# A change to a kernel

A Trainium2 kernel in Tile. Each change is traced through the code before it is run; then its result is given, and at the end why.

## The inputs

From the reference program:

~~~python
D_MODEL = 1024
BATCH = 1
SEQ = 1024
DEPTH = 2
N_A = max(1, DEPTH // 2)
N_B = DEPTH - N_A
D_RNN = 1280
RNN_BLOCKS = 10
RNN_BW = D_RNN // RNN_BLOCKS
CONV_WIDTH = 4
LRU_C = 8.0
N_HEADS = 8
QK_NOPE = 128
QK_ROPE = 64
V_DIM = 128
KV_RANK = 256
Q_RANK = 384
ROPE_THETA = 10000.0
Q_BLOCK = 128
ATTN_SCALE = (QK_NOPE + QK_ROPE) ** -0.5
EPS = 1e-6
kernel_name = "yoco_rglru_mla_hybrid"
_drawn_inputs = setup_inputs
def setup_inputs(seed: int = 0) -> dict:
    key = jax.random.key(seed)
    ks = jax.random.split(key, 24)
    f32 = jnp.float32
    nrm = lambda k, shape, fan_in: jax.random.normal(k, shape, f32) * (fan_in ** -0.5)
    gain = lambda k, shape: 1.0 + 0.02 * jax.random.normal(k, shape, f32)
    small = lambda k, shape: 0.01 * jax.random.normal(k, shape, f32)
    u = jax.random.uniform(ks[8], (N_A, D_RNN), f32, 0.9, 0.999)
    a0 = u ** (1.0 / LRU_C)
    lam = jnp.log(a0) - jnp.log1p(-a0)
    return {
        "x": jax.random.normal(ks[0], (BATCH, SEQ, D_MODEL), f32),
        "norm_a": gain(ks[1], (N_A, D_MODEL)),
        "w_in_a": nrm(ks[2], (N_A, D_MODEL, 2 * D_RNN), D_MODEL),
        "conv_w": nrm(ks[3], (N_A, CONV_WIDTH, D_RNN), CONV_WIDTH),
        "conv_b": small(ks[4], (N_A, D_RNN)),
        "w_rg": nrm(ks[5], (N_A, RNN_BLOCKS, RNN_BW, RNN_BW), RNN_BW),
        "b_rg": small(ks[6], (N_A, D_RNN)),
        "w_ig": nrm(ks[7], (N_A, RNN_BLOCKS, RNN_BW, RNN_BW), RNN_BW),
        "b_ig": small(ks[9], (N_A, D_RNN)),
        "lru_lambda": lam,
        "w_out_a": nrm(ks[10], (N_A, D_RNN, D_MODEL), D_RNN),
        "norm_kv": gain(ks[11], (D_MODEL,)),
        "w_dkv": nrm(ks[12], (D_MODEL, KV_RANK + QK_ROPE), D_MODEL),
        "kv_norm": gain(ks[13], (KV_RANK,)),
        "w_uk": nrm(ks[14], (KV_RANK, N_HEADS, QK_NOPE), KV_RANK),
        "w_uv": nrm(ks[15], (KV_RANK, N_HEADS, V_DIM), KV_RANK),
        "norm_b": gain(ks[16], (N_B, D_MODEL)),
        "w_in_b": nrm(ks[17], (N_B, D_MODEL, Q_RANK + N_HEADS * V_DIM), D_MODEL),
        "q_norm": gain(ks[18], (N_B, Q_RANK)),
        "w_uq": nrm(ks[19], (N_B, Q_RANK, N_HEADS, QK_NOPE + QK_ROPE), Q_RANK),
        "w_out_b": nrm(ks[20], (N_B, N_HEADS * V_DIM, D_MODEL), N_HEADS * V_DIM),
        "final_norm": gain(ks[21], (D_MODEL,)),
    }
def setup_inputs(seed=0):
    import zlib
    import numpy as np
    out = dict(_drawn_inputs(seed))
    spreads = {}
    factors = {'norm_a': 5.453,
     'b_rg': 8.0,
     'b_ig': 8.0,
     'norm_kv': 8.0,
     'kv_norm': 8.0,
     'norm_b': 8.0,
     'q_norm': 8.0,
     'final_norm': 2.748}
    for name, (base, spread) in spreads.items():
        noise = np.random.default_rng([zlib.crc32(name.encode()), seed]).standard_normal(out[name].shape)
        drawn = base * np.exp(spread * noise) if base else spread * noise
        out[name] = __import__('jax').numpy.asarray(drawn.astype(out[name].dtype))
    for name, factor in factors.items():
        out[name] = (out[name] * factor).astype(out[name].dtype)
    return out
~~~

## The kernel

This version passes the check below.

~~~python
from contextlib import ExitStack
import numpy as np
import concourse.bass as bass
import concourse.tile as tile
from concourse import mybir
from concourse.masks import make_identity
F32 = mybir.dt.float32
F32R = mybir.dt.float32r
AF = mybir.ActivationFunctionType
ALU = mybir.AluOpType
AX = mybir.AxisListType
PSUM = bass.MemoryType.PSUM
DRAM = bass.MemoryType.DRAM
S = 1024
D = 1024
NKT = 8
NCT = 10
NH = 8
EPS = 1e-6
SCALE = 192 ** -0.5
NEG = -1e30
P = 128
NPAGES = 36
NSPILL = 4
WPRI = 50
GSIG = 0
PEORD = 0
TLS = 0
DEPQ = "gpsimd"
LOOK = 2
FILL = (1, 1, 1, 1, 1, 1, 1, 1)
PVD = 2
TF = 2
HW = 512
NA, CW, CB, BR, BI, LAM, NKV, KVN, NB, QN, FN, NVEC = 0, 8, 48, 58, 68, 78, 88, 96, 98, 106, 109, 117
def trunk(tc, xT, wina, vecs, wgate, wouta, winc, wuk, wuv, wuq, wuqr, woutb, rope, outT, dbg=None):
    nc = tc.nc
    V, A, T, G = nc.vector, nc.scalar, nc.tensor, nc.gpsimd
    dbg = dbg or {}
    DQ = getattr(nc, DEPQ)
    es = ExitStack()
    if PEORD:
        es.enter_context(tc.manual_schedule(engines={mybir.EngineType.PE}))
    con = es.enter_context(tc.tile_pool(name="con", bufs=1))
    pgs = es.enter_context(tc.tile_pool(name="pgs", bufs=NPAGES))
    wp = es.enter_context(tc.tile_pool(name="wp", bufs=4))
    dp = es.enter_context(tc.tile_pool(name="dp", bufs=1, space=DRAM))
    uid = [0]
    def nm(s):
        uid[0] += 1
        return f"{s}_{uid[0]}"
    def page(dt=F32R):
        return pgs.tile([P, S], dt, tag="pg", name=nm("pg"))
    def f(ap):
        return ap.bitcast(F32)
    def hl(src, hi, lo):
        A.activation(out=hi, in_=src, func=AF.Copy)
        V.tensor_tensor(out=lo, in0=src, in1=f(hi), op=ALU.subtract)
    def wload(src, n, gain=None, tag="w", pool=wp, rb=2, hb=4, pri=True, cast=False):
        with tc.high_priority(offset=WPRI if pri else 0):
            raw = pool.tile([P, n], F32, tag=tag + "r", bufs=rb, name=nm("wr"))
            hi = pool.tile([P, n], F32R, tag=tag + "h", bufs=hb, name=nm("wh"))
            lo = pool.tile([P, n], F32R, tag=tag + "l", bufs=hb, name=nm("wl"))
            nc.sync.dma_start(out=raw, in_=src)
            if gain is not None:
                k = n // P
                r3 = raw.rearrange("p (k m) -> p k m", m=P)
                V.tensor_tensor(out=r3, in0=r3, in1=gain.unsqueeze(2).to_broadcast([P, k, P]), op=ALU.mult)
            if cast:
                G.dma_start(out=hi, in_=src)
                V.tensor_tensor(out=lo, in0=raw, in1=f(hi), op=ALU.subtract)
            else:
                hl(raw, hi, lo)
        return hi, lo
    def wtile(src, nk, gain=None, step=4, cast=False):
        ks = []
        for k0 in range(0, nk, step):
            k1 = min(nk, k0 + step)
            hi, lo = wload(src[:, k0 * P:k1 * P], (k1 - k0) * P, None if gain is None else gain[:, k0:k1], cast=cast)
            for k in range(k1 - k0):
                ks.append((hi[:, k * P:(k + 1) * P], lo[:, k * P:(k + 1) * P]))
        return ks
    def mm3(ps, w, r, first, last):
        T.matmul(out=ps, lhsT=w[0], rhs=r[0], start=first, stop=False)
        T.matmul(out=ps, lhsT=w[0], rhs=r[1], start=False, stop=False)
        T.matmul(out=ps, lhsT=w[1], rhs=r[0], start=False, stop=last)
    def mmt(ps, ws, rs, sl, first=True, last=True):
        n = len(ws)
        for k in range(n):
            mm3(ps, ws[k], (rs[k][0][:, sl], rs[k][1][:, sl]), first and k == 0, last and k == n - 1)
    def hs(h):
        return slice(h * HW, (h + 1) * HW)
    vec = con.tile([P, NVEC], F32, name="vec")
    nc.sync.dma_start(out=vec, in_=vecs)
    tiny = con.tile([P, 1], F32, name="tiny")
    V.memset(tiny, 1e-30)
    onesd = con.tile([P, P], F32, name="onesd")
    V.memset(onesd, 1.0)
    def rstd(acc_half, out, ps, inv, y, u):
        T.matmul(out=ps, lhsT=onesd, rhs=acc_half, start=True, stop=True)
        A.activation(out=y, in_=ps, func=AF.Abs_reciprocal_sqrt, scale=inv)
        V.tensor_tensor(out=u, in0=y, in1=y, op=ALU.mult)
        V.scalar_tensor_tensor(out=u, in0=ps, scalar=inv, in1=u, op0=ALU.mult, op1=ALU.mult)
        V.scalar_tensor_tensor(out=out, in0=u, scalar=-3.0, in1=y, op0=ALU.add, op1=ALU.mult)
    def sumsq(acc, sq, first, n):
        if first:
            V.scalar_tensor_tensor(out=acc, in0=acc, scalar=EPS * n / P, in1=sq, op0=ALU.add, op1=ALU.add)
        else:
            V.tensor_tensor(out=acc, in0=acc, in1=sq, op=ALU.add)
    def byr(out, src, r):
        V.scalar_tensor_tensor(out=out, in0=src, scalar=-0.5, in1=r, op0=ALU.mult, op1=ALU.mult)
    ident = con.tile([P, P], F32, name="ident")
    make_identity(nc, ident)
    mask = con.tile([P, P], F32, name="mask")
    G.memset(mask, 0.0)
    G.affine_select(out=mask, in_=mask, compare_op=ALU.is_ge, fill=NEG, base=0, pattern=[[-1, P]], channel_multiplier=1)
    pr_ = ExitStack()
    rbp = pr_.enter_context(tc.tile_pool(name="rbp", bufs=1))
    pa = ExitStack()
    ta = pa.enter_context(tc.tile_pool(name="ta", bufs=2))
    pp = ExitStack()
    psp = pp.enter_context(tc.tile_pool(name="psp", bufs=8, space=PSUM))
    def tt(dt=F32):
        return ta.tile([P, HW], dt, tag="t", bufs=14, name=nm("t"))
    def pst():
        return psp.tile([P, HW], F32, tag="ps", name=nm("ps"))
    spc = con.tile([P, 2, NCT], F32, name="spc")
    lam = vec[:, LAM:LAM + NCT]
    def softplus():
        tl_ = [con.tile([P, NCT], F32, name=f"sp{i}") for i in range(5)]
        ti = con.tile([P, NCT], mybir.dt.int32, name="spi")
        y, n, fr, p_, q = tl_
        V.tensor_scalar(out=y, in0=lam, scalar1=-1.0, scalar2=None, op0=ALU.mult)
        V.tensor_tensor(out=y, in0=y, in1=lam, op=ALU.min)
        V.tensor_scalar(out=y, in0=y, scalar1=-87.0, scalar2=None, op0=ALU.max)
        V.tensor_scalar(out=n, in0=y, scalar1=1.4426950408889634, scalar2=None, op0=ALU.mult)
        V.tensor_copy(out=ti, in_=n)
        V.tensor_copy(out=n, in_=ti)
        V.scalar_tensor_tensor(out=fr, in0=n, scalar=-0.693359375, in1=y, op0=ALU.mult, op1=ALU.add)
        V.scalar_tensor_tensor(out=fr, in0=n, scalar=2.12194440e-4, in1=fr, op0=ALU.mult, op1=ALU.add)
        c = 1.0
        cs = []
        for k in range(1, 13):
            c /= k
            cs.append(c)
        V.tensor_scalar(out=p_, in0=fr, scalar1=cs[-1], scalar2=None, op0=ALU.mult)
        for k in range(len(cs) - 2, -1, -1):
            V.scalar_tensor_tensor(out=p_, in0=p_, scalar=cs[k], in1=fr, op0=ALU.add, op1=ALU.mult)
        V.tensor_scalar(out=n, in0=n, scalar1=127.0, scalar2=8388608.0, op0=ALU.add, op1=ALU.mult)
        V.tensor_copy(out=ti, in_=n)
        V.scalar_tensor_tensor(out=y, in0=p_, scalar=1.0, in1=ti.bitcast(F32), op0=ALU.add, op1=ALU.mult)
        V.tensor_scalar(out=n, in0=y, scalar1=2.0, scalar2=None, op0=ALU.add)
        V.reciprocal(out=fr, in_=n)
        V.tensor_tensor(out=fr, in0=fr, in1=y, op=ALU.mult)
        V.tensor_tensor(out=q, in0=fr, in1=fr, op=ALU.mult)
        V.tensor_scalar(out=p_, in0=q, scalar1=1.0 / 19, scalar2=None, op0=ALU.mult)
        for k in (17, 15, 13, 11, 9, 7, 5, 3):
            V.scalar_tensor_tensor(out=p_, in0=p_, scalar=1.0 / k, in1=q, op0=ALU.add, op1=ALU.mult)
        V.scalar_tensor_tensor(out=p_, in0=p_, scalar=1.0, in1=fr, op0=ALU.add, op1=ALU.mult)
        V.tensor_scalar(out=n, in0=lam, scalar1=-1.0, scalar2=0.0, op0=ALU.mult, op1=ALU.max)
        V.scalar_tensor_tensor(out=n, in0=p_, scalar=2.0, in1=n, op0=ALU.mult, op1=ALU.add)
        for i, s in enumerate((-8.0, 8.0)):
            V.tensor_scalar(out=spc[:, i, :], in0=n, scalar1=s, scalar2=None, op0=ALU.mult)
    accp = rbp.tile([P, S], F32, tag="rb", bufs=1, name="accp")
    wx, wg, xs, xrs = [], [], [], []
    def xload(k):
        xr = page(F32)
        nc.sync.dma_start(out=xr, in_=xT[:, k, :])
        xrs.append(xr)
    def xsplit(k):
        g = vec[:, NA + k:NA + k + 1]
        xh, xl = page(), page()
        A.activation(out=xh, in_=xrs[k], func=AF.Copy, scale=g)
        V.scalar_tensor_tensor(out=xl, in0=xrs[k], scalar=g, in1=f(xh), op0=ALU.mult, op1=ALU.subtract)
        xs.append((xh, xl))
    def wpart(src, k0):
        hi, lo = wload(src[:, k0 * P:(k0 + 4) * P], 4 * P, pri=False)
        return [(hi[:, k * P:(k + 1) * P], lo[:, k * P:(k + 1) * P]) for k in range(4)]
    warm = pst()
    for i in range(14):
        T.matmul(out=warm[:, 0:P], lhsT=onesd, rhs=onesd, start=True, stop=True)
    xload(0)
    wx += wpart(wina[0], 0)
    xsplit(0)
    xload(1)
    wg += wpart(wina[NCT], 0)
    xsplit(1)
    for k in range(2, NKT):
        xload(k)
    for k in range(2, 4):
        xsplit(k)
    wx += wpart(wina[0], 4)
    wg += wpart(wina[NCT], 4)
    for k in range(4, NKT):
        xsplit(k)
    ps0 = [pst() for _ in range(4)]
    for k in range(NKT):
        for i in range(4):
            mm3(ps0[i], (wx, wg)[i // 2][k], (xs[k][0][:, hs(i % 2)], xs[k][1][:, hs(i % 2)]), k == 0, k == NKT - 1)
    for k in range(NKT):
        if k == 0:
            A.activation(out=accp, in_=xrs[k], func=AF.Square)
        else:
            A.activation(out=xrs[k], in_=xrs[k], func=AF.Square)
            sumsq(accp, xrs[k], k == 1, D)
    rb = accp
    for h in range(2):
        t1, t2 = tt(), tt()
        rstd(accp[:, hs(h)], rb[:, hs(h)], pst(), 1.0 / D, t1, t2)
    softplus()
    ys = []
    def conv(ct, ps):
        cwv = [vec[:, CW + NCT * j + ct:CW + NCT * j + ct + 1] for j in range(4)]
        cbv = vec[:, CB + ct:CB + ct + 1]
        xcs = []
        xb_prev = None
        for h in range(2):
            xb = ta.tile([P, 3 + HW], F32, tag="xb", name=nm("xb"))
            if h == 0:
                V.memset(xb[:, 0:3], 0.0)
            else:
                V.tensor_copy(out=xb[:, 0:3], in_=xb_prev[:, HW:HW + 3])
            byr(xb[:, 3:], ps[h], rb[:, hs(h)])
            xb_prev = xb
            xc = tt()
            A.activation(out=xc, in_=xb[:, 3:], func=AF.Identity, scale=cwv[3], bias=cbv)
            for j in (2, 1, 0):
                V.scalar_tensor_tensor(out=xc, in0=xb[:, j:j + HW], scalar=cwv[j], in1=xc, op0=ALU.mult, op1=ALU.add)
            xch = tt(F32R)
            xcl = tt(F32R)
            hl(xc, xch, xcl)
            xcs.append((xc, xch, xcl))
        return xcs
    def gates_a(ct, wg, pgs_):
        gt = page(F32)
        for h in range(2):
            if pgs_ is None:
                pg = pst()
                mmt(pg, wg, xs, hs(h))
            else:
                pg = pgs_[h]
            gf = gt[:, hs(h)]
            byr(gf, pg, rb[:, hs(h)])
            if GSIG:
                sg = tt()
                A.activation(out=sg, in_=gf, func=AF.Sigmoid)
                V.tensor_tensor(out=gf, in0=gf, in1=sg, op=ALU.mult)
            else:
                A.activation(out=gf, in_=gf, func=AF.Silu)
        return gt
    def rgig(ct, ws, xcs):
        rgh, rgl = ws
        st = []
        for h in range(2):
            xc, xch, xcl = xcs[h]
            pr, pi = pst(), pst()
            mm3(pr, (rgh[:, 0:P], rgl[:, 0:P]), (xch, xcl), True, True)
            mm3(pi, (rgh[:, P:], rgl[:, P:]), (xch, xcl), True, True)
            thr, thi = tt(), tt()
            A.activation(out=thr, in_=pr, func=AF.Sigmoid, bias=vec[:, BR + ct:BR + ct + 1])
            A.activation(out=thi, in_=pi, func=AF.Sigmoid, bias=vec[:, BI + ct:BI + ct + 1])
            V.tensor_tensor(out=xc, in0=xc, in1=thi, op=ALU.mult)
            st.append((xc, thr))
        return st
    def tail(ct, st, gt):
        av = []
        for h in range(2):
            xc, thr = st[h]
            th, a_ = tt(), tt()
            A.activation(out=th, in_=thr, func=AF.Tanh, scale=spc[:, 1, ct:ct + 1])
            A.activation(out=a_, in_=thr, func=AF.Exp, scale=spc[:, 0, ct:ct + 1])
            A.activation(out=thr, in_=a_, func=AF.Square)
            V.scalar_tensor_tensor(out=thr, in0=thr, scalar=1.0, in1=th, op0=ALU.add, op1=ALU.mult)
            av.append(a_)
        yh, yl = page(), page()
        for h in range(2):
            b_, thr = st[h]
            A.activation(out=thr, in_=thr, func=AF.Sqrt, bias=tiny)
            V.tensor_tensor(out=b_, in0=b_, in1=thr, op=ALU.mult)
            V.tensor_tensor_scan(out=b_, data0=av[h], data1=b_, initial=0.0 if h == 0 else st[0][0][:, HW - 1:HW],
                                 op0=ALU.mult, op1=ALU.add)
            gf = gt[:, hs(h)]
            V.tensor_tensor(out=gf, in0=gf, in1=b_, op=ALU.mult)
            hl(gf, yh[:, hs(h)], yl[:, hs(h)])
        ys.append((yh, yl))
    prev = None
    for ct in range(NCT):
        ps = ps0[:2] if ct == 0 else psn
        ws = wload(wgate[ct], 2 * P, tag="s", pool=ta, rb=1, hb=1, cast=True)
        if ct + 1 < NCT:
            wx = wtile(wina[ct + 1], NKT, cast=True)
        else:
            wo = wtile(wouta[0], NCT)
        xcs = conv(ct, ps)
        gt = gates_a(ct, wg, None if ct else ps0[2:])
        if prev is not None:
            tail(*prev)
        if ct + 1 < NCT:
            wg = wtile(wina[NCT + ct + 1], NKT, cast=True)
            psn = [pst(), pst()]
            for h in range(2):
                mmt(psn[h], wx, xs, hs(h))
            prev = (ct, rgig(ct, ws, xcs), gt)
    pso = [pst(), pst()]
    for h in range(2):
        mmt(pso[h], wo[:8], ys, hs(h), last=False)
    tail(ct, rgig(ct, ws, xcs), gt)
    if 'y' in dbg:
        for ct in range(NCT):
            nc.sync.dma_start(out=dbg['y'][ct, 0], in_=f(ys[ct][0]))
            nc.sync.dma_start(out=dbg['y'][ct, 1], in_=f(ys[ct][1]))
    gkv, gb = vec[:, NKV:NKV + NKT], vec[:, NB:NB + NKT]
    order = [(winc[m], NKT, gkv if m < 3 else gb) for m in range(6 + NH)]
    wq_ = []
    def wnext():
        if order:
            wq_.append(wtile(*order.pop(0)))
        return wq_.pop(0)
    x1d = dp.tile([NKT, P, S], F32, name="x1d")
    xs1 = [(page(), page()) for _ in range(NKT)]
    acc1 = rbp.tile([P, S], F32, tag="rb", bufs=1, name="acc1")
    def out_a(dt, h, po):
        xr = ta.tile([P, HW], F32, tag="xb", name=nm("xr"))
        nc.sync.dma_start(out=xr, in_=xT[:, dt, hs(h)])
        x1 = tt()
        V.tensor_tensor(out=x1, in0=po, in1=xr, op=ALU.add)
        hl(x1, xs1[dt][0][:, hs(h)], xs1[dt][1][:, hs(h)])
        DQ.dma_start(out=x1d[dt, :, hs(h)], in_=x1)
        if dt == 0:
            A.activation(out=acc1[:, hs(h)], in_=x1, func=AF.Square)
        else:
            sq = tt()
            A.activation(out=sq, in_=x1, func=AF.Square)
            sumsq(acc1[:, hs(h)], sq, dt == 1, D)
    w1 = wtile(wouta[1], NCT)
    ps1 = [pst(), pst()]
    for h in range(2):
        mmt(ps1[h], w1[:8], ys, hs(h), last=False)
    for dt, w, pp_ in ((0, wo, pso), (1, w1, ps1)):
        for h in range(2):
            mmt(pp_[h], w[8:], ys[8:], hs(h), first=False)
            out_a(dt, h, pp_[h])
    for dt in range(2, NKT):
        w = wtile(wouta[dt], NCT)
        if dt + 1 == NKT:
            wq_.append(wtile(*order.pop(0)))
        for h in range(2):
            po = pst()
            mmt(po, w, ys, hs(h))
            out_a(dt, h, po)
    if 'x1' in dbg:
        for k in range(NKT):
            nc.sync.dma_start(out=dbg['x1'][k, 0], in_=f(xs1[k][0]))
            nc.sync.dma_start(out=dbg['x1'][k, 1], in_=f(xs1[k][1]))
    pa.close()
    pc = ExitStack()
    tcp = pc.enter_context(tc.tile_pool(name="tcp", bufs=2, reuse_waits="tile"))
    cs = tcp.tile([P, S], F32, name="cs", bufs=1)
    sn = tcp.tile([P, S], F32, name="sn", bufs=1)
    nc.sync.dma_start(out=cs, in_=rope[0])
    nc.sync.dma_start(out=sn, in_=rope[1])
    def lowrank(n):
        return ([(page(), page()) for _ in range(n)], [page(F32) for _ in range(n)],
                [tcp.tile([P, HW], F32, tag=f"acc{h}", name=nm("acc"), bufs=1) for h in range(2)])
    def raw_in(st, j, h, ps):
        _, ts, acc = st
        t = ts[j][:, hs(h)]
        byr(t, ps, r1[:, hs(h)])
        if j == 0:
            A.activation(out=acc[h], in_=t, func=AF.Square)
        else:
            sq = tcp.tile([P, HW], F32, tag="t1", name=nm("sq"))
            A.activation(out=sq, in_=t, func=AF.Square)
            sumsq(acc[h], sq, j == 1, P * len(ts))
    def normed(st, gcol, fac):
        out, ts, acc = st
        n = len(ts)
        gs = tcp.tile([P, n], F32, tag="gs", name=nm("gs"))
        V.tensor_scalar(out=gs, in0=vec[:, gcol:gcol + n], scalar1=-0.5 * fac, scalar2=None, op0=ALU.mult)
        for h in range(2):
            t1 = tcp.tile([P, HW], F32, tag="t1", name=nm("t1"))
            t2 = tcp.tile([P, HW], F32, tag="t2", name=nm("t2"))
            rstd(acc[h], acc[h], pst(), 1.0 / (P * n), t1, t2)
            for j in range(n):
                t = ts[j][:, hs(h)]
                V.scalar_tensor_tensor(out=t, in0=t, scalar=gs[:, j:j + 1], in1=acc[h], op0=ALU.mult, op1=ALU.mult)
                hl(t, out[j][0][:, hs(h)], out[j][1][:, hs(h)])
        return out
    r1 = acc1
    skv = lowrank(2)
    pk = [[pst(), pst()] for _ in range(2)]
    for j in range(2):
        w = wnext()
        if j == 0:
            for h in range(2):
                mmt(pk[j][h], w[:7], xs1, hs(h), last=False)
            for h in range(2):
                mmt(pk[j][h], w[7:], xs1[7:], hs(h), first=False)
        else:
            for h in range(2):
                mmt(pk[j][h], w, xs1, hs(h))
    for h in range(2):
        t1 = tcp.tile([P, HW], F32, tag="t1", name=nm("t1"))
        t2 = tcp.tile([P, HW], F32, tag="t2", name=nm("t2"))
        rstd(acc1[:, hs(h)], r1[:, hs(h)], pst(), 1.0 / D, t1, t2)
    for j in range(2):
        for h in range(2):
            raw_in(skv, j, h, pk[j][h])
    sgn = con.tile([P, 1], F32, name="sgn")
    for j in range(4):
        V.memset(sgn[32 * j:32 * j + 32, :], -1.0 if j % 2 == 0 else 1.0)
    w = wnext()
    R1, R2 = page(), page()
    for h in range(2):
        ps = pst()
        mmt(ps, w, xs1, hs(h))
        ta_ = tcp.tile([P, HW], F32, tag="ka", name=nm("ka"))
        tb_ = tcp.tile([P, HW], F32, tag="kb", name=nm("kb"))
        byr(ta_, ps, r1[:, hs(h)])
        for j in range(4):
            i = j ^ 1
            DQ.dma_start(out=tb_[32 * j:32 * j + 32, :], in_=ta_[32 * i:32 * i + 32, :])
        V.tensor_tensor(out=ta_, in0=ta_, in1=cs[:, hs(h)], op=ALU.mult)
        V.scalar_tensor_tensor(out=tb_, in0=tb_, scalar=sgn, in1=sn[:, hs(h)], op0=ALU.mult, op1=ALU.mult)
        V.tensor_tensor(out=ta_, in0=ta_, in1=tb_, op=ALU.add)
        hl(ta_, R1[:, hs(h)], R2[:, hs(h)])
    ckv = normed(skv, KVN, 1.0)
    sq_ = lowrank(3)
    for j in range(3):
        w = wnext()
        for h in range(2):
            ps = pst()
            mmt(ps, w, xs1, hs(h))
            raw_in(sq_, j, h, ps)
    gd = dp.tile([NH, P, S], F32, name="gd")
    def gate_b(j):
        w = wnext()
        gt = page(F32)
        for h in range(2):
            ps = pst()
            mmt(ps, w, xs1, hs(h))
            g = gt[:, hs(h)]
            byr(g, ps, r1[:, hs(h)])
            t = tcp.tile([P, HW], F32, tag="t1", name=nm("tg"))
            A.activation(out=t, in_=g, func=AF.Sigmoid)
            V.tensor_tensor(out=g, in0=g, in1=t, op=ALU.mult)
        DQ.dma_start(out=gd[j], in_=gt)
    gate_b(0)
    cq = normed(sq_, QN, SCALE)
    gate_b(1)
    qsd = dp.tile([4, 2 * P, S], F32, name="qsd")
    for g in range(2):
        wa, wb = wtile(wuqr[2 * g], 3), wtile(wuqr[2 * g + 1], 3)
        for h in range(2):
            pA, pB = pst(), pst()
            mmt(pA, wa, cq, hs(h))
            mmt(pB, wb, cq, hs(h))
            for c, (o1, o2, op) in enumerate(((cs, sn, ALU.subtract), (sn, cs, ALU.add))):
                t1 = tcp.tile([P, HW], F32, tag="t1", name=nm("t1"))
                t2 = tcp.tile([P, HW], F32, tag="t2", name=nm("t2"))
                V.tensor_tensor(out=t1, in0=pA, in1=o1[:, hs(h)], op=ALU.mult)
                V.tensor_tensor(out=t2, in0=pB, in1=o2[:, hs(h)], op=ALU.mult)
                V.tensor_tensor(out=t1, in0=t1, in1=t2, op=op)
                th = tcp.tile([P, HW], F32R, tag="th", name=nm("th"))
                tl = tcp.tile([P, HW], F32R, tag="tl", name=nm("tl"))
                hl(t1, th, tl)
                DQ.dma_start(out=qsd[c, g * P:(g + 1) * P, hs(h)], in_=f(th))
                DQ.dma_start(out=qsd[2 + c, g * P:(g + 1) * P, hs(h)], in_=f(tl))
    for j in range(2, NH):
        gate_b(j)
    pc.close()
    pr_.close()
    pp.close()
    pt = ExitStack()
    tp = pt.enter_context(tc.tile_pool(name="tp", bufs=2, reuse_waits="tile"))
    pss = pt.enter_context(tc.tile_pool(name="pss", bufs=2, space=PSUM, reuse_waits="tile"))
    def pm():
        return pss.tile([P, HW], F32, tag="pm", bufs=4, name=nm("pm"))
    vt = {}
    def kqv(hd):
        wk, wq = wtile(wuk[hd], 2), wtile(wuq[hd], 3)
        k, q = (page(), page()), (page(), page())
        qs = tp.tile([P, S], F32R, tag="qs", name=nm("qs"))
        for c in range(4):
            nc.sync.dma_start(out=f(qs[32 * c:32 * c + 32, :]), in_=qsd[c, 32 * hd:32 * hd + 32, :])
        def proj(w, src, dst, h):
            ps = pm()
            mmt(ps, w, src, hs(h))
            hl(ps, dst[0][:, hs(h)], dst[1][:, hs(h)])
        work = [lambda a=a, h=h: proj(*a, h) for a in ((wq, cq, q), (wk, ckv, k)) for h in range(2)]
        if hd % 2 == 0:
            uh, ul = wload(wuv[hd // 2], 512)
            v = [(page(), page()) for _ in range(2)]
            vt[hd // 2] = v
            def vals(sp):
                ps = pm()
                for sb in range(2):
                    o = ps[:, sb * 256:(sb + 1) * 256]
                    c0 = (sp * 2 + sb) * P
                    for kt in range(2):
                        ch, cl = ckv[kt][0][:, c0:c0 + P], ckv[kt][1][:, c0:c0 + P]
                        u = slice(kt * 256, (kt + 1) * 256)
                        T.matmul(out=o, lhsT=ch, rhs=uh[:, u], start=kt == 0, stop=False)
                        T.matmul(out=o, lhsT=ch, rhs=ul[:, u], start=False, stop=False)
                        T.matmul(out=o, lhsT=cl, rhs=uh[:, u], start=False, stop=kt == 1)
                t = v[sp // 2]
                sl = slice((sp % 2) * HW, (sp % 2 + 1) * HW)
                hl(ps, t[0][:, sl], t[1][:, sl])
            work += [lambda sp=sp: vals(sp) for sp in range(4)]
        return (k, q, qs), work
    def scores(hd, qb, k, q, qs):
        nk = (qb + 1) * P
        ps = pss.tile([P, S], F32, tag="s", name=nm("s"))
        ql = slice(qb * P, nk)
        o = P if nk == 5 * P else 0
        sc = ps[:, o:o + nk]
        for c0, c1 in ((0, min(nk, HW - o)), (HW - o, nk)):
            if c0 >= c1:
                continue
            c = slice(c0, c1)
            T.matmul(out=sc[:, c], lhsT=q[0][:, ql], rhs=k[0][:, c], start=True, stop=False)
            T.matmul(out=sc[:, c], lhsT=q[0][:, ql], rhs=k[1][:, c], start=False, stop=False)
            T.matmul(out=sc[:, c], lhsT=q[1][:, ql], rhs=k[0][:, c], start=False, stop=False)
            T.matmul(out=sc[:, c], lhsT=qs[:, ql], rhs=R1[:, c], start=False, stop=False)
            T.matmul(out=sc[:, c], lhsT=qs[:, ql], rhs=R2[:, c], start=False, stop=True)
        V.tensor_tensor(out=sc[:, ql], in0=sc[:, ql], in1=mask, op=ALU.add)
        m = tp.tile([P, 1], F32, tag="m", bufs=4, name=nm("m"))
        V.tensor_reduce(out=m, in_=sc, axis=AX.X, op=ALU.max, negate=True)
        p_ = page(F32)
        l = tp.tile([P, 1], F32, tag="l", bufs=4, name=nm("l"))
        A.activation(out=p_[:, 0:nk], in_=sc, func=AF.Exp, bias=m, accum_out=l)
        V.reciprocal(out=l, in_=l)
        V.tensor_scalar(out=p_[:, 0:nk], in0=p_[:, 0:nk], scalar1=l, scalar2=None, op0=ALU.mult)
        return p_
    def transposes(qb, p_, pts):
        for b0 in range(0, qb + 1, 4):
            b1 = min(qb + 1, b0 + 4)
            ps = pm()
            for b in range(b0, b1):
                T.transpose(out=ps[:, (b - b0) * P:(b - b0 + 1) * P], in_=p_[:, b * P:(b + 1) * P], identity=ident)
            th, tl = pts[b0 // 4]
            c = (qb % 4) * P
            src = ps[:, 0:(b1 - b0) * P].rearrange("p (k q) -> p k q", q=P)
            hl(src, th[:, 0:b1 - b0, c:c + P], tl[:, 0:b1 - b0, c:c + P])
    def pv(hd, g, pts):
        ps = pm()
        v = vt[hd // 2]
        nb = 4 * (g + 1)
        for b in range(nb):
            c = slice(max(0, b - 4 * g) * P, HW)
            vs = slice((b % 4) * 256 + (hd % 2) * P, (b % 4) * 256 + (hd % 2) * P + P)
            vh, vl = v[b // 4][0][:, vs], v[b // 4][1][:, vs]
            th, tl = pts[b // 4][0][:, b % 4, c], pts[b // 4][1][:, b % 4, c]
            T.matmul(out=ps[:, c], lhsT=vh, rhs=th, start=b == 0, stop=False)
            T.matmul(out=ps[:, c], lhsT=vh, rhs=tl, start=False, stop=False)
            T.matmul(out=ps[:, c], lhsT=vl, rhs=th, start=False, stop=b == nb - 1)
        y = gates[hd][:, hs(g)]
        V.tensor_tensor(out=y, in0=ps, in1=y, op=ALU.mult)
        if hd < NSPILL and g == 1:
            DQ.dma_start(out=gd[hd], in_=gates[hd])
    gates = []
    ysb = [None] * NH
    def ysplit(hd):
        if hd < NSPILL:
            gates[hd] = page(F32)
            nc.sync.dma_start(out=gates[hd], in_=gd[hd])
        yh, yl = page(), page()
        for h in range(2):
            hl(gates[hd][:, hs(h)], yh[:, hs(h)], yl[:, hs(h)])
        ysb[hd] = (yh, yl)
    heads, work = {}, []
    heads[0], work = kqv(0)
    for wk in work:
        wk()
    work = []
    items = [(hd, qb) for hd in range(NH) for qb in range(8)]
    pend = {}
    pts = {}
    late = []
    for i in range(LOOK):
        pend[items[i]] = scores(*items[i], *heads[0])
    for i, (hd, qb) in enumerate(items):
        if qb == 0:
            gt = page(F32)
            nc.sync.dma_start(out=gt, in_=gd[hd])
            gates.append(gt)
            if hd + 1 < NH:
                heads[hd + 1], work = kqv(hd + 1)
        if i + LOOK < len(items):
            nh = items[i + LOOK]
            if nh[1] == 0:
                while work:
                    work.pop(0)()
            pend[nh] = scores(*nh, *heads[nh[0]])
        for _ in range(FILL[qb]):
            if work:
                work.pop(0)()
        g = qb // 4
        if qb % 4 == 0:
            pts[hd, g] = [tuple(tp.tile([P, 4, HW], F32R, tag=f"pt{i}", name=nm("pt")) for i in range(2)) for _ in range(g + 1)]
        transposes(qb, pend.pop((hd, qb)), pts[hd, g])
        if qb % 4 == 3:
            late.append((i, hd, g, pts.pop((hd, g))))
        if late and i - late[0][0] >= PVD:
            pv(*late.pop(0)[1:])
        if hd == NH - 1 and qb < NH - 1:
            ysplit(qb)
    while late:
        pv(*late.pop(0)[1:])
    if 'y2' in dbg:
        for j in range(NH):
            nc.sync.dma_start(out=dbg['y2'][j], in_=gates[j] if j >= NSPILL else gd[j])
    ysplit(NH - 1)
    wob = []
    for dt in range(NKT):
        wh, wl = page(), page()
        for c in range(2):
            raw = wp.tile([P, HW], F32, tag="wr", bufs=2, name=nm("wr"))
            nc.sync.dma_start(out=raw, in_=woutb[dt, :, hs(c)])
            hl(raw, wh[:, hs(c)], wl[:, hs(c)])
        wob.append([(wh[:, k * P:(k + 1) * P], wl[:, k * P:(k + 1) * P]) for k in range(NKT)])
    pt.close()
    pd = ExitStack()
    td = pd.enter_context(tc.tile_pool(name="td", bufs=2, reuse_waits="tile"))
    psd = pd.enter_context(tc.tile_pool(name="psd", bufs=8, space=PSUM, reuse_waits="tile"))
    fn = td.tile([P, NKT], F32, name="fn", bufs=1)
    V.tensor_scalar(out=fn, in0=vec[:, FN:FN + NKT], scalar1=-0.5, scalar2=None, op0=ALU.mult)
    for c0, n in ((0, 512), (512, 256), (768, 256)):
        c = slice(c0, c0 + n)
        x2s = []
        acc = td.tile([P, n], F32, tag="acc", name=nm("acc"))
        for dt in range(NKT):
            po = psd.tile([P, HW], F32, tag="ps", name=nm("po"))[:, 0:n]
            mmt(po, wob[dt], ysb, c)
            x2 = td.tile([P, n], F32, tag="x2", name=nm("x2"), bufs=10)
            nc.sync.dma_start(out=x2, in_=x1d[dt, :, c])
            V.tensor_tensor(out=x2, in0=po, in1=x2, op=ALU.add)
            if dt == 0:
                A.activation(out=acc, in_=x2, func=AF.Square)
            else:
                sq = td.tile([P, n], F32, tag="sq", name=nm("sq"))
                A.activation(out=sq, in_=x2, func=AF.Square)
                sumsq(acc, sq, dt == 1, D)
            x2s.append(x2)
        t1 = td.tile([P, n], F32, tag="t1", name=nm("t1"))
        t2 = td.tile([P, n], F32, tag="t2", name=nm("t2"))
        rstd(acc, acc, psd.tile([P, HW], F32, tag="ps", name=nm("po"))[:, 0:n], 1.0 / D, t1, t2)
        for dt in range(NKT):
            V.scalar_tensor_tensor(out=x2s[dt], in0=x2s[dt], scalar=fn[:, dt:dt + 1], in1=acc, op0=ALU.mult, op1=ALU.mult)
            nc.sync.dma_start(out=outT[dt, :, c], in_=x2s[dt])
    pd.close()
    es.close()
def layouts(i):
    a = {k: np.asarray(v) for k, v in i.items()}
    c = np.ascontiguousarray
    def tiles(w, mt):
        k, m = w.shape
        return c(w.reshape(k // P, P, m // mt, mt).transpose(2, 1, 0, 3).reshape(m // mt, P, -1))
    def cols(v):
        return v.reshape(-1, P).T
    o = {}
    o["xT"] = c(a["x"][0].T.reshape(NKT, P, S).transpose(1, 0, 2))
    o["wina"] = tiles(a["w_in_a"][0], P)
    vec = [cols(a["norm_a"][0])] + [cols(a["conv_w"][0][j]) for j in range(4)]
    vec += [cols(a[n][0]) for n in ("conv_b", "b_rg", "b_ig", "lru_lambda")]
    vec += [cols(a["norm_kv"]), cols(a["kv_norm"]), cols(a["norm_b"][0]), cols(a["q_norm"][0]), cols(a["final_norm"])]
    o["vecs"] = c(np.concatenate(vec, axis=1))
    o["wgate"] = c(np.concatenate([a["w_rg"][0], a["w_ig"][0]], axis=2))
    o["wouta"] = tiles(a["w_out_a"][0], P)
    dkv, inb = a["w_dkv"], a["w_in_b"][0]
    o["winc"] = tiles(np.concatenate([dkv, dkv[:, 256:], inb], axis=1), P)
    o["wuk"] = tiles(a["w_uk"].reshape(256, -1), P)
    o["wuv"] = tiles(a["w_uv"].reshape(256, -1), 256)
    uq = a["w_uq"][0]
    o["wuq"] = tiles(c(uq[:, :, :128]).reshape(384, -1), P)
    r = uq[:, :, 128:].reshape(384, 2, 4, 2, 32).transpose(0, 1, 3, 2, 4)
    o["wuqr"] = tiles(c(r).reshape(384, 512), P)
    o["woutb"] = tiles(a["w_out_b"][0], P)
    inv = (10000.0 ** (-np.arange(0, 64, 2) / 64.0)).astype(np.float32)
    ang = np.arange(S, dtype=np.float32)[None, :] * np.tile(inv, 4)[:, None]
    o["rope"] = c(np.stack([np.cos(ang), np.sin(ang)]).astype(np.float32))
    return o
def kernel(**inputs):
    import concourse.bacc as _bacc
    from concourse.bass_utils import run_bass_kernel_spmd as _run
    arrays = layouts(inputs)
    nc = _bacc.Bacc("TRN2", target_bir_lowering=False, num_devices=1)
    args = [nc.dram_tensor(n, v.shape, mybir.dt.from_np(v.dtype), kind="ExternalInput").ap() for n, v in arrays.items()]
    out = nc.dram_tensor("outT", (NKT, P, S), F32, kind="ExternalOutput").ap()
    with tile.TileContext(nc, schedule_with_timeline_sim=bool(TLS)) as tc:
        trunk(tc, *args, out)
    r = _run(nc, [arrays], core_ids=[0])
    y = r.results[0]["outT"].reshape(D, S)
    return np.ascontiguousarray(y.T)[None]
~~~

## The check

Each version is built for the chip and then run in the instruction-level simulator with its race detector on. The run must end, and the outputs must be finite and agree with the reference within bounds. A version can fail by a data race, a semaphore race, a deadlock, NaN or inf, wrong values, a read of memory that it has not written, or a refusal by the build. The simulator fills memory that was never written with NaN and refuses most reads of bytes that still belong to an earlier tile. Tile gives a tile its slot at its first write; tiles of one tag take their slots in the order in which the code first writes them, while other ready work may be reordered; a deadlock over slots is found when the kernel is built. The race detector takes semaphore waits and drains, with what follows from them, as order. Queue order serves between TensorE's matmuls and transposes, except in the row-tile case below; on another engine it does not order a compute instruction's write after an earlier compute instruction's read, whatever the distance. It also counts as data races, when nothing orders them, two engines on one PSUM bank and 32-partition quadrant, reads included; two matmuls from different row tiles of one tiling mode into one bank and quadrant; and two Pool instructions in which different Q7 cores both read or both write the same 16 partitions, the cores being counted from each operand's start partition. A wait on an engine's compute instruction covers its earlier compute instructions. Most reads of SBUF or PSUM bytes last written under another tensor's name are refused, padding included.

## Change 1, to the kernel above

~~~diff
--- before.py
+++ after.py
@@ -24,12 +24,14 @@
 NSPILL = 4
 WPRI = 50
 GSIG = 0
+WOUT_AT = (0, 2, 4)
+DPART = ((0, 0, 2), (0, 2, 4), (0, 4, 6), (1, 0, 2), (1, 2, 4), (1, 4, 6))
 PEORD = 0
 TLS = 0
 DEPQ = "gpsimd"
 LOOK = 2
 FILL = (1, 1, 1, 1, 1, 1, 1, 1)
-PVD = 2
+PVD = 1
 TF = 2
 HW = 512
 NA, CW, CB, BR, BI, LAM, NKV, KVN, NB, QN, FN, NVEC = 0, 8, 48, 58, 68, 78, 88, 96, 98, 106, 109, 117
@@ -96,8 +98,15 @@
     V.memset(tiny, 1e-30)
     onesd = con.tile([P, P], F32, name="onesd")
     V.memset(onesd, 1.0)
-    def rstd(acc_half, out, ps, inv, y, u):
-        T.matmul(out=ps, lhsT=onesd, rhs=acc_half, start=True, stop=True)
+    onesr = con.tile([P, P], F32R, name="onesr")
+    V.tensor_copy(out=onesr, in_=onesd)
+    def rstd(acc_half, out, ps, inv, y, u, parts=None):
+        if parts is None:
+            T.matmul(out=ps, lhsT=onesd, rhs=acc_half, start=True, stop=True)
+        else:
+            hl(acc_half, *parts)
+            T.matmul(out=ps, lhsT=onesr, rhs=parts[0], start=True, stop=False)
+            T.matmul(out=ps, lhsT=onesr, rhs=parts[1], start=False, stop=True)
         A.activation(out=y, in_=ps, func=AF.Abs_reciprocal_sqrt, scale=inv)
         V.tensor_tensor(out=u, in0=y, in1=y, op=ALU.mult)
         V.scalar_tensor_tensor(out=u, in0=ps, scalar=inv, in1=u, op0=ALU.mult, op1=ALU.mult)
@@ -359,6 +368,8 @@
     sn = tcp.tile([P, S], F32, name="sn", bufs=1)
     nc.sync.dma_start(out=cs, in_=rope[0])
     nc.sync.dma_start(out=sn, in_=rope[1])
+    def parts2():
+        return [tcp.tile([P, HW], F32R, tag=t, name=nm(t)) for t in ("th", "tl")]
     def lowrank(n):
         return ([(page(), page()) for _ in range(n)], [page(F32) for _ in range(n)],
                 [tcp.tile([P, HW], F32, tag=f"acc{h}", name=nm("acc"), bufs=1) for h in range(2)])
@@ -380,7 +391,7 @@
         for h in range(2):
             t1 = tcp.tile([P, HW], F32, tag="t1", name=nm("t1"))
             t2 = tcp.tile([P, HW], F32, tag="t2", name=nm("t2"))
-            rstd(acc[h], acc[h], pst(), 1.0 / (P * n), t1, t2)
+            rstd(acc[h], acc[h], pst(), 1.0 / (P * n), t1, t2, parts2())
             for j in range(n):
                 t = ts[j][:, hs(h)]
                 V.scalar_tensor_tensor(out=t, in0=t, scalar=gs[:, j:j + 1], in1=acc[h], op0=ALU.mult, op1=ALU.mult)
@@ -402,7 +413,7 @@
     for h in range(2):
         t1 = tcp.tile([P, HW], F32, tag="t1", name=nm("t1"))
         t2 = tcp.tile([P, HW], F32, tag="t2", name=nm("t2"))
-        rstd(acc1[:, hs(h)], r1[:, hs(h)], pst(), 1.0 / D, t1, t2)
+        rstd(acc1[:, hs(h)], r1[:, hs(h)], pst(), 1.0 / D, t1, t2, parts2())
     for j in range(2):
         for h in range(2):
             raw_in(skv, j, h, pk[j][h])
@@ -473,7 +484,7 @@
     pp.close()
     pt = ExitStack()
     tp = pt.enter_context(tc.tile_pool(name="tp", bufs=2, reuse_waits="tile"))
-    pss = pt.enter_context(tc.tile_pool(name="pss", bufs=2, space=PSUM, reuse_waits="tile"))
+    pss = es.enter_context(tc.tile_pool(name="pss", bufs=2, space=PSUM, reuse_waits="tile"))
     def pm():
         return pss.tile([P, HW], F32, tag="pm", bufs=4, name=nm("pm"))
     vt = {}
@@ -556,18 +567,34 @@
             T.matmul(out=ps[:, c], lhsT=vl, rhs=th, start=False, stop=b == nb - 1)
         y = gates[hd][:, hs(g)]
         V.tensor_tensor(out=y, in0=ps, in1=y, op=ALU.mult)
+        if g == 0:
+            ysb[hd] = (page(), page())
+        hl(y, ysb[hd][0][:, hs(g)], ysb[hd][1][:, hs(g)])
         if hd < NSPILL and g == 1:
-            DQ.dma_start(out=gd[hd], in_=gates[hd])
+            for i in range(2):
+                DQ.dma_start(out=ysd[hd, i], in_=f(ysb[hd][i]))
     gates = []
     ysb = [None] * NH
-    def ysplit(hd):
-        if hd < NSPILL:
-            gates[hd] = page(F32)
-            nc.sync.dma_start(out=gates[hd], in_=gd[hd])
-        yh, yl = page(), page()
-        for h in range(2):
-            hl(gates[hd][:, hs(h)], yh[:, hs(h)], yl[:, hs(h)])
-        ysb[hd] = (yh, yl)
+    ysd = dp.tile([NSPILL, 2, P, S], F32, name="ysd")
+    def yload(hd):
+        ysb[hd] = (page(), page())
+        for i in range(2):
+            nc.sync.dma_start(out=f(ysb[hd][i]), in_=ysd[hd, i])
+    wob = []
+    def wout(dt):
+        w = (page(), page())
+        for c in range(2):
+            raw = wp.tile([P, HW], F32, tag="wr", bufs=2, name=nm("wr"))
+            nc.sync.dma_start(out=raw, in_=woutb[dt, :, hs(c)])
+            if c == 0:
+                G.dma_start(out=w[0], in_=woutb[dt])
+            V.tensor_tensor(out=w[1][:, hs(c)], in0=raw, in1=f(w[0][:, hs(c)]), op=ALU.subtract)
+        wob.append([(w[0][:, k * P:(k + 1) * P], w[1][:, k * P:(k + 1) * P]) for k in range(NKT)])
+    ahead = {}
+    def dpart(dt, k0, k1):
+        if k0 == 0:
+            ahead[dt] = pm()
+        mmt(ahead[dt], wob[dt][k0:k1], ysb[k0:k1], hs(0), first=k0 == 0, last=False)
     heads, work = {}, []
     heads[0], work = kqv(0)
     for wk in work:
@@ -586,54 +613,63 @@
             gates.append(gt)
             if hd + 1 < NH:
                 heads[hd + 1], work = kqv(hd + 1)
+            else:
+                work = [lambda a=a: dpart(*a) for a in DPART]
         if i + LOOK < len(items):
             nh = items[i + LOOK]
-            if nh[1] == 0:
+            if nh[1] == 0 and nh[0]:
                 while work:
                     work.pop(0)()
             pend[nh] = scores(*nh, *heads[nh[0]])
-        for _ in range(FILL[qb]):
+        for _ in range(FILL[qb] if hd + 1 < NH or qb else 0):
             if work:
                 work.pop(0)()
         g = qb // 4
         if qb % 4 == 0:
             pts[hd, g] = [tuple(tp.tile([P, 4, HW], F32R, tag=f"pt{i}", name=nm("pt")) for i in range(2)) for _ in range(g + 1)]
+        if late and i - late[0][0] >= PVD:
+            pv(*late.pop(0)[1:])
         transposes(qb, pend.pop((hd, qb)), pts[hd, g])
         if qb % 4 == 3:
             late.append((i, hd, g, pts.pop((hd, g))))
-        if late and i - late[0][0] >= PVD:
-            pv(*late.pop(0)[1:])
-        if hd == NH - 1 and qb < NH - 1:
-            ysplit(qb)
+        if hd == NH - 1:
+            for j in range(2 * qb, min(2 * qb + 2, NSPILL)):
+                yload(j)
+            if qb in WOUT_AT:
+                wout(len(wob))
     while late:
         pv(*late.pop(0)[1:])
-    if 'y2' in dbg:
-        for j in range(NH):
-            nc.sync.dma_start(out=dbg['y2'][j], in_=gates[j] if j >= NSPILL else gd[j])
-    ysplit(NH - 1)
-    wob = []
-    for dt in range(NKT):
-        wh, wl = page(), page()
-        for c in range(2):
-            raw = wp.tile([P, HW], F32, tag="wr", bufs=2, name=nm("wr"))
-            nc.sync.dma_start(out=raw, in_=woutb[dt, :, hs(c)])
-            hl(raw, wh[:, hs(c)], wl[:, hs(c)])
-        wob.append([(wh[:, k * P:(k + 1) * P], wl[:, k * P:(k + 1) * P]) for k in range(NKT)])
+    while work:
+        work.pop(0)()
+    for dt in range(len(wob), NKT):
+        wout(dt)
     pt.close()
     pd = ExitStack()
     td = pd.enter_context(tc.tile_pool(name="td", bufs=2, reuse_waits="tile"))
-    psd = pd.enter_context(tc.tile_pool(name="psd", bufs=8, space=PSUM, reuse_waits="tile"))
     fn = td.tile([P, NKT], F32, name="fn", bufs=1)
     V.tensor_scalar(out=fn, in0=vec[:, FN:FN + NKT], scalar1=-0.5, scalar2=None, op0=ALU.mult)
+    def final(c, n, x2s, acc):
+        t1 = td.tile([P, n], F32, tag="t1", name=nm("t1"))
+        t2 = td.tile([P, n], F32, tag="t2", name=nm("t2"))
+        rstd(acc, acc, pm()[:, 0:n], 1.0 / D, t1, t2)
+        for dt in range(NKT):
+            V.scalar_tensor_tensor(out=x2s[dt], in0=x2s[dt], scalar=fn[:, dt:dt + 1], in1=acc, op0=ALU.mult, op1=ALU.mult)
+            nc.sync.dma_start(out=outT[dt, :, c], in_=x2s[dt])
+    todo = None
     for c0, n in ((0, 512), (512, 256), (768, 256)):
         c = slice(c0, c0 + n)
         x2s = []
         acc = td.tile([P, n], F32, tag="acc", name=nm("acc"))
         for dt in range(NKT):
-            po = psd.tile([P, HW], F32, tag="ps", name=nm("po"))[:, 0:n]
-            mmt(po, wob[dt], ysb, c)
-            x2 = td.tile([P, n], F32, tag="x2", name=nm("x2"), bufs=10)
+            x2 = td.tile([P, n], F32, tag="x2", name=nm("x2"), bufs=12)
             nc.sync.dma_start(out=x2, in_=x1d[dt, :, c])
+            k0 = 0
+            if c0 == 0 and dt in ahead:
+                po = ahead[dt]
+                k0 = max(a[2] for a in DPART if a[0] == dt)
+            else:
+                po = pm()[:, 0:n]
+            mmt(po, wob[dt][k0:], ysb[k0:], c, first=k0 == 0)
             V.tensor_tensor(out=x2, in0=po, in1=x2, op=ALU.add)
             if dt == 0:
                 A.activation(out=acc, in_=x2, func=AF.Square)
@@ -642,12 +678,10 @@
                 A.activation(out=sq, in_=x2, func=AF.Square)
                 sumsq(acc, sq, dt == 1, D)
             x2s.append(x2)
-        t1 = td.tile([P, n], F32, tag="t1", name=nm("t1"))
-        t2 = td.tile([P, n], F32, tag="t2", name=nm("t2"))
-        rstd(acc, acc, psd.tile([P, HW], F32, tag="ps", name=nm("po"))[:, 0:n], 1.0 / D, t1, t2)
-        for dt in range(NKT):
-            V.scalar_tensor_tensor(out=x2s[dt], in0=x2s[dt], scalar=fn[:, dt:dt + 1], in1=acc, op0=ALU.mult, op1=ALU.mult)
-            nc.sync.dma_start(out=outT[dt, :, c], in_=x2s[dt])
+            if dt == 1 and todo:
+                final(*todo)
+        todo = (c, n, x2s, acc)
+    final(*todo)
     pd.close()
     es.close()
 def layouts(i):
~~~

### Trace

1. Hunks in order.
- Constants: `WOUT_AT = (0, 2, 4)`, `DPART` (six (dt, k0, k1) triples), `PVD` 2 to 1.
- `onesr` (F32R, pool `con`); `rstd` gains a hi/lo path with two matmuls.
- `parts2()`: tags `th`, `tl` of `tcp`, used by `normed` and the `acc1` `rstd`.
- `pss` moves from `pt` to `es`, so tags `pm` (4 slots, one bank each) and `s` (2 slots, two banks each) outlive attention.
- `pv` now splits into `ysb` pages and spills heads 0..3 to the new DRAM tile `ysd`; `yload`, `wout`, `dpart` and `ahead` are new.
- Main loop: `dpart` work in head 7, `pv` moved ahead of `transposes`, `yload`/`wout` calls.
- Final stage: `psd` removed, `pm()` used, `x2` at 12 slots, `final` deferred.

2. `onesr` and `parts2`. `V.tensor_copy(out=onesr, in_=onesd)` writes all of it before any matmul. `hl(acc_half, *parts)` writes both parts before the two matmuls; `start=True` then `stop=True` form one group in a fresh `pst()` bank. Each `th`/`tl` is freed after its own matmul. In the `acc1` call, `pk` holds 4 of the 8 `ps` slots, and `rstd` takes one more. Nothing blocks.

3. Pool nesting. `pss` is entered on `es` after `tp` is entered on `pt`. `pt.close()` releases `tp` while `pss` stays open; `td` opens later and closes before `es`. PSUM holds 4 + 2×2 = 8 banks and `psd` is gone, so the banks fit. Whether the builder minds closing `tp` before a later-opened PSUM pool: the Trainium skill does not say; this stays open.

4. Main loop timing with `PVD = 1`. `late` gets (hd, 0) at qb 3 and (hd, 1) at qb 7; each is popped at the next `i`, before `transposes`. So `pv(hd,0)` runs at qb 4 and `pv(hd,1)` at qb 0 of the next head. `pt0`/`pt1` have 2 slots: the g=1 tiles are first written in `transposes(4)`, after `pv(hd,0)` has read the g=0 tile, which frees it. `pv(7,1)` runs from the trailing `while late`.

5. Does `dpart` find its operands? In head 7, `FILL` gives 0 pops at qb 0 and one per qb after.
- qb 0 end: `yload(0)`, `yload(1)`, `wout(0)`. `ysd[0..3]` were written in `pv(hd,1)` of heads 0..3, both halves.
- qb 1: `dpart(0,0,2)` reads `wob[0]`, `ysb[0:2]`; then `yload(2)`, `yload(3)`.
- qb 2: `dpart(0,2,4)`; then `wout(1)`.
- qb 3: `dpart(0,4,6)` reads `ysb[4]`, `ysb[5]`, written in earlier heads.
- qb 4..6: `dpart(1,…)` read `wob[1]`; `wout(2)` at qb 4.
Every operand is written first. The final stage resumes at `k0 = 6` with `first=False`; `ahead[0]` and `ahead[1]` own a bank each, so no other `start=True` clears their bits. These two hold 2 of 4 `pm` slots; the other `pm` tiles are freed by their own `hl` or add, and rotate through the remaining 2.

6. `wout`. `G.dma_start(out=w[0], in_=woutb[dt])` casts F32 to F32R; the Trainium skill page "DMA: Bandwidth & Descriptors" ties a cast, including one into float32r, to the GpSimd queue, which `G` is. `w[1]` is written half by half. Legal.

7. Pages in head 7, against 36. `cq` and `ckv` are dead after `kqv(7)`'s work. At qb 4: R 2, k/q 4, v 4, gate 1, `ysb[0..7]` 16, `p_` up to 3, `wob[0..2]` 6: 36. `wob[2]` is first written after `transposes(4)`, which frees one `p_`; 28 pages are held long, 8 (k, q, R-free `p_`) turn over. Recount of the long-held ones: R 2, k/q 4, v 4, gate 1, ysb 16, wob 6 = 33, leaving 3 for `p_`; the figure 28 was wrong, 33 stands. It fits with no slack. After the loop: ysb 16 + wob 16 = 32.
Middle head 6, qb 0..7: R 2, ckv 4, cq 6, k/q of heads 6 and 7 8, v 4, gate 1, `ysb[4..6]` 6, `p_` 3 = 34. Head 5 while `kqv(6)` works: ckv 4, cq 6, R 2, k/q 8, v old and new 8, gate 1, `ysb[4..5]` 4, `p_` 3 = 36. Tight, and it fits.

8. The deferred `final`. `todo` is set after a chunk's loop and run at `dt == 1` of the next. Are there enough `x2` slots? `x2` has `bufs=12`.
- Chunk 0: 8 tiles live until `final(chunk 0)` and its output DMAs.
- Chunk 1, dt 0 and 1: 10 live; then `final(chunk 0)` is issued. It needs `acc` of chunk 0, `t1`, `t2` and a `pm` slot, none of which depends on a later `x2`. It frees 8.
- Chunk 1, dt 2..7: 8 live. Chunk 2, dt 0, 1: 10, then `final(chunk 1)`.
Peak 10 of 12. `acc` has 2 slots: chunk 2's `acc` is first written at dt 0, needing chunk 0's freed by `final(chunk 0)`, already issued. No cycle.

9. Is `final` run twice on a chunk? `if dt == 1 and todo` fires once per chunk, and `todo` is replaced at the end of each chunk; the last `final(*todo)` takes chunk 2. Chunks 0, 1, 2 each run once, with their own `c`, `n`, `x2s`, `acc`. The EPS term still enters at `dt == 1`.

10. SBUF in the final stage, per partition. `pgs` 36×4096 = 147456. `wp`: `wr` 2×2048, `wh` 4×2048, `wl` 4×2048 = 20480. `con`: `vec` 468, four [P,P] tiles 2048, small tiles under 1 KiB: about 3500. `td`: `x2` 24576, `acc`, `sq`, `t1`, `t2` 4096 each = 16384, `fn` 32: about 41000. Sum about 212,400 against about 208 KiB = 212,992 as the Trainium skill page "SBUF — State Buffer" gives it. The passing attention stage holds `qs` 8192 + `pt0`,`pt1` 2×2×8192 = 32768, plus `m`, `l`: 40960 + small, the same as `td`'s 40960 + `fn`. In bytes: 147456 + 20480 + 40960 = 208896, leaving 4096 for `con` and the small tiles. `con` with 32-byte rounding: `vec` 480, `tiny` 32, `onesd`, `onesr`, `ident`, `mask` 2048, `spc` 96, six softplus tiles 384, `sgn` 32 = 3072. Attention adds `m`, `l` 8×32 = 256: 212,224; the final stage adds 32: 212,000. Both lie under 212,992, by 768 and 992 bytes; the exact usable size is only approximate.

11. Values. `pv` multiplies half `g` of the gate and splits it at once into `ysb[hd]` half `g`; `yload` restores hi and lo bit for bit through `f(...)`. Head order in `ysb` matches `wob[dt][k]`. Writing an F32R page through its F32 view by `nc.sync` is a plain copy with equal dtypes on both sides.

12. Weighing. No certain fault was found. The possible ones, in order: a slot deadlock at build from the page pool, which reaches 36 of 36 in heads 5 and 7; a refusal for SBUF space, with under 1 KiB of margin; the pool closing order of step 3. The riskiest new access is the accumulation into `ahead[dt]` across the `pt.close()` boundary, closed by `pss = es.enter_context(...)` and `first=k0 == 0`. The forecast is a pass, with the page count as the main doubt.

Verdict before the run: it passes the check (chance of passing: 57 in 100).

### Result

The version passed the check.

## Why change 1 passed

A near version deadlocked:

~~~text
DeadlockException: Deadlock detected!
Tile pt_1457_7341 (needed by I-7352, InstActivation from kernel.py::59) is waiting for a slot of tag 'pt0' of pool 'tp' (bufs=2); all of that tag's slots are held by pt_1414_7156, pt_1455_7339.
Tile wr_1485_7490 (needed by I-7491, InstDMACopy from kernel.py::588) is waiting for a slot of tag 'wr' of pool 'wp' (bufs=2); all of that tag's slots are held by wr_1481_7481, wr_1482_7485.
Tile pm_1471_7400 (needed by I-7401, InstMatmult from kernel.py::565) is waiting for a slot of tag 'pm' of pool 'pss' (bufs=4); all of that tag's slots are held by pm_1429_7193, pm_1454_7332, pm_1460_7350, pm_1470_7395.
[cut]
~~~

From that version to this one:

~~~diff
--- before.py
+++ after.py
@@ -32,5 +32,5 @@
 LOOK = 2
 FILL = (1, 1, 1, 1, 1, 1, 1, 1)
-PVD = 2
+PVD = 1
 TF = 2
 HW = 512
@@ -628,9 +628,9 @@
         if qb % 4 == 0:
             pts[hd, g] = [tuple(tp.tile([P, 4, HW], F32R, tag=f"pt{i}", name=nm("pt")) for i in range(2)) for _ in range(g + 1)]
+        if late and i - late[0][0] >= PVD:
+            pv(*late.pop(0)[1:])
         transposes(qb, pend.pop((hd, qb)), pts[hd, g])
         if qb % 4 == 3:
             late.append((i, hd, g, pts.pop((hd, g))))
-        if late and i - late[0][0] >= PVD:
-            pv(*late.pop(0)[1:])
         if hd == NH - 1:
             for j in range(2 * qb, min(2 * qb + 2, NSPILL)):
~~~

The fragile place is qb 4–5 of head 7, where `ahead[0]` and `ahead[1]` hold 2 of the 4 `pm` slots until the final stage. At qb 4 `transposes` writes two new `pt0` tiles. With `bufs=2`, the second needs the slot of the g=0 tile, and only `pv(7,0)` frees that slot.

In the near version `pv(7,0)` comes after `transposes` of qb 5. The `b0 = 4` `pm` tile of qb 4 and that of qb 5 both wait to copy into the slotless `pt0` tile. That makes 2 + 2 = 4 slots, so `pv` cannot get its `ps = pm()`. In the message `pt_1457` waits on `pt_1414` and `pt_1455`, and `pm_1471` waits on four holders. Counting the `nm` calls of head 7, these are `pm_1429` and `pm_1454` (the `ahead` tiles) and `pm_1460` and `pm_1470` (the stalled transposes). The original kernel had the same order but no `ahead`, so two slots stayed free for `pv`.

The rule comes from the check and the code: tiles of one tag are first written in code order, so the tile whose use frees a slot must still find a slot of its own when it queues behind tiles waiting for that slot. `PVD = 1`, with `pv(*late.pop(0)[1:])` placed before `transposes`, frees the g=0 tile before any g=1 write. Either hunk alone likely suffices (not run).

On a chip. No chip run of this version is shown, and a pass in the simulator leaves that open.

The trace in hindsight. Steps 4 and 5 decided it, though step 12 named another access as riskiest.

The page counts are false, recounted in code order:
- Step 7, head 7, "fits with no slack": the peak is 35, because k, q and R are freed before the last `p_` is written.
- Step 7, head 5, "= 36": the peak is 34, because the last new v pair arrives after head 5's k/q are freed.
- Step 7, head 6, "= 34": the peak is 35, at qb 0, with v 8 and two gates.
- Step 12, "36 of 36 in heads 5 and 7": 34 and 35.

Step 5's "`hl` or add" leaves out `pv`, whose `pm` tile is freed by its `ALU.mult`, and step 9's `if dt == 1 and todo` does not fire in chunk 0, where `todo` is `None`; neither slip changes the outcome.

Step 10 rested on an approximate limit, as it says. The result settles space, pages and step 3's closing order for the build.

To carry over. When a change parks long-lived accumulators in a shared PSUM tag, recount the remaining slots against tiles that stall on another tag. Check that the instruction freeing that other tag gets its PSUM slot before the stalled tiles use up the rest.
